# A change to a kernel

A Trainium2 kernel in raw Bass. Each change is traced through the code before it is run; then its result is given, and at the end why.

## The inputs

From the reference program:

~~~python
D_MODEL = 1024
BATCH = 1
SEQ = 1024
DEPTH = 1
N_META = 16
CHUNK = 128
Q_BLOCK = 128
PAD = CHUNK - N_META
D_SSD = 2 * D_MODEL
SSD_HEAD_DIM = 64
H_SSD = D_SSD // SSD_HEAD_DIM
SSD_GROUPS = 4
D_STATE = 128
CONV_K = 4
CONV_DIM = D_SSD + 2 * SSD_GROUPS * D_STATE
H_ATT = 16
ATT_HEAD_DIM = 64
D_ATT = H_ATT * ATT_HEAD_DIM
N_COLS = D_SSD + CONV_DIM + H_SSD + D_ATT + 3 * D_ATT + H_ATT + 2 * D_MODEL
EPS = 1e-6
PLE_DIM = 256
HEAD_DIM = 64
DIFF_HEADS = 4
DIFF_QK = 2 * HEAD_DIM
DIFF_V = 2 * HEAD_DIM
DIFF_WIDTH = DIFF_HEADS * DIFF_V
DIL_HEADS = 8
DIL_WIDTH = DIL_HEADS * HEAD_DIM
DIL_PATTERNS = ((128, 1), (512, 4), (2048, 16))
MIX_WIDTH = DIFF_WIDTH + DIL_WIDTH
NORM_EPS = 1e-6
MASK_VALUE = -1e30
IN_SPLIT_SIZES = (
    DIFF_HEADS * DIFF_QK,
    DIFF_HEADS * DIFF_QK,
    DIFF_WIDTH,
    DIL_WIDTH,
    DIL_WIDTH,
    DIL_WIDTH,
    MIX_WIDTH,
)
IN_WIDTH = sum(IN_SPLIT_SIZES)
_drawn_inputs = setup_inputs
def setup_inputs(seed=0):
    out = dict(first_inputs(seed))
    for name, value in second_inputs(seed + 1).items():
        if name != "x":
            out[name + "_2"] = value
    return out
def setup_inputs(seed=0):
    import zlib
    import numpy as np
    out = dict(_drawn_inputs(seed))
    spreads = {}
    factors = {'mix_norm_g_2': 6.635,
     'diff_q_norm_g_2': 8.0,
     'diff_k_norm_g_2': 8.0,
     'lambda_q1_2': 6.07,
     'lambda_k1_2': 4.399,
     'lambda_k2_2': 3.909,
     'diff_sub_norm_g_2': 8.0,
     'dil_q_norm_g_2': 8.0,
     'dil_k_norm_g_2': 8.0,
     'ple_norm_g_2': 8.0}
    for name, (base, spread) in spreads.items():
        noise = np.random.default_rng([zlib.crc32(name.encode()), seed]).standard_normal(out[name].shape)
        drawn = base * np.exp(spread * noise) if base else spread * noise
        out[name] = __import__('jax').numpy.asarray(drawn.astype(out[name].dtype))
    for name, factor in factors.items():
        out[name] = (out[name] * factor).astype(out[name].dtype)
    return out
~~~

## The kernel

This version passes the check below. Parts that the changes do not touch are left out, as marked.

~~~python
import concourse.bass as bass
from concourse import mybir
from contextlib import ExitStack
import math
F32 = mybir.dt.float32
F32R = mybir.dt.float32r
BF16 = mybir.dt.bfloat16
ALU = mybir.AluOpType
ACT = mybir.ActivationFunctionType
P = 128
D = 1024
T = 1024
META = 16
L = META + T
KT = D // P
CH = T // P
GROUPS, HG = 4, 8
# ... lines 18 to 21 left out
THIRDS = [(0, 348), (348, 696), (696, 1040)]
HALVES = [(META, META + 512), (META + 512, L)]
def chunk_cols(c):
    return (0, META) if c == 0 else (META + P * (c - 1), META + P * c)
USED = []
def semaphore(nc, ctx, name):
    USED.append(ctx.enter_context(nc.semaphore(name)))
    return USED[-1]
def clear_semaphores(nc):
    with nc.Block() as block:
        @block.gpsimd
        def _(pool):
            for s in USED:
                pool.sem_clear(s)
    USED.clear()
class Chain:
    def __init__(self, eng, sem, per=0, i=0):
        self.eng, self.sem, self.per, self.i, self.n = eng, sem, per, i, 0
    def step(self, ins):
        ins.then_inc(self.sem, 1)
        self.n += 1
        return self.n
    def after(self, n):
# ... lines 45 to 50 stand in the diff
        nc.tensor.matmul(out, w_hi[:, k], a_lo(k), start=False, stop=False)
        last = nc.tensor.matmul(out, w_lo[:, k], a_hi(k), start=False, stop=(k == kk - 1 and final))
    return last
class Kernel:
    def __init__(self, d, s):
        self.d, self.s = d, s
class Weights:
    def __init__(self, nc, ctx, name, raw_slots=4):
        self.nc, self.R = nc, raw_slots
        self.raw = ctx.enter_context(nc.sbuf_tensor(name + "_raw", [P, raw_slots, KT, P], F32))
        self.hi = ctx.enter_context(nc.sbuf_tensor(name + "_hi", [P, 2, KT, P], F32R))
        self.lo = ctx.enter_context(nc.sbuf_tensor(name + "_lo", [P, 2, KT, P], F32R))
        s = lambda n: semaphore(nc, ctx, name + n)
        self.loaded = [s(f"_loaded{r}") for r in range(raw_slots)]
        self.raw_free = s("_raw_free")
        self.hi_done = s("_hi_done")
        self.turns = s("_turns")
        self.ready = s("_split")
        self.used = s("_used")
    def credits_raw(self, eng):
        eng.sem_inc(self.raw_free, self.R)
    def credits_used(self, eng):
        eng.sem_inc(self.used, 2)
    def load(self, eng, i, per, n, src):
        eng.wait_ge(self.raw_free, i * per + n + 1)
        eng.dma_start(self.raw[:, n % self.R].rearrange("p k n -> p (k n)"), src).then_inc(self.loaded[n % self.R], 16)
    def split(self, eng, i, per, n):
        r = n % self.R
        eng.wait_ge(self.loaded[r], 16 * (i * (per // self.R) + n // self.R + 1))
        eng.wait_ge(self.used, i * per + n + 1)
        eng.sem_inc(self.turns, 1)
        self.nc.gpsimd.tensor_scalar(self.hi[:, n % 2], self.raw[:, r], 1.0, 1.0, ALU.mult, ALU.mult).then_inc(self.hi_done, 1)
        eng.wait_ge(self.hi_done, i * per + n + 1)
        self.nc.gpsimd.tensor_tensor(self.lo[:, n % 2], self.raw[:, r], self.hi[:, n % 2].bitcast(F32),
                                     ALU.subtract).then_inc(self.ready, 1)
        eng.wait_ge(self.ready, i * per + n + 1)
        eng.sem_inc(self.raw_free, 1)
    def wait(self, eng, i, per, n):
        eng.wait_ge(self.ready, i * per + n + 1)
def norm_phase(nc, K, name, xT, cols, pieces, gain, u_hi, u_lo):
    C = cols
    with ExitStack() as ctx:
        sq = ctx.enter_context(nc.sbuf_tensor(name + "_sq", [P, 2, C], F32))
# ... lines 94 to 100 left out
        ps = K.psum
        @block.scalar
        def _(act):
# ... lines 104 to 108 left out
            for j, (a, b) in enumerate(pieces):
                nc.scalar.activation(rt[:, a:b], ps[:, 512 * j:512 * j + b - a], ACT.Sqrt, scale=1.0 / D,
                                     bias=K.eps[:, 0:1]).then_inc(rooted, 1)
            for k in range(KT):
                act.wait_ge(scaled, k + 1)
                nc.scalar.activation(u_hi[:, k], un[:, k % 2], ACT.Copy).then_inc(hi_ok, 1)
        @block.tensor
        def _(pe):
            for k in range(KT):
                pe.wait_ge(squared, k + 1)
                for j, (a, b) in enumerate(pieces):
# ... lines 120 to 138 left out
def load_phase(nc, K, xT):
    with ExitStack() as ctx:
# ... lines 141 to 144 left out
        turned, copied = s("x_turned"), s("x_copied")
        ms = s("eps_set")
        block = ctx.enter_context(nc.Block())
        ps = K.psum
# ... lines 149 to 192 left out
def small_phase(nc, K, u_hi, u_lo, sm):
    NCH = CH + 1
    with ExitStack() as ctx:
        sb = lambda n, sh, dt=F32: ctx.enter_context(nc.sbuf_tensor(n, sh, dt))
# ... lines 197 to 210 left out
        w_in, w_split, proj, V, A, G, X, pemm, st = (s("dtf_" + n) for n in
            ["loaded", "wsplit", "projected", "dve", "act", "pool", "x", "pe", "stored"])
        block = ctx.enter_context(nc.Block())
        ps = K.psum
# ... lines 215 to 310 left out
                nc.vector.tensor_copy(sm[:, g, 2], B["sp"][:, :, h])
                ch.link(tt(sm[:, g, 3], alast[:, :, h], acs[:, :, h], ALU.subtract))
            ch.link(nc.vector.memset(onesL[:, 0:1], 1.0))
def ssd_phase(nc, K, u_hi, u_lo, sm):
    NCH, NP = CH + 1, 6 * 3
    with ExitStack() as ctx:
        sb = lambda n, sh, dt=F32: ctx.enter_context(nc.sbuf_tensor(n, sh, dt))
        W = Weights(nc, ctx, "ws", 2)
# ... lines 319 to 332 left out
        proj_ok, raw_ok, conv_ok, silu_ok = s("proj"), s("raw"), s("conv"), s("silu")
# ... lines 334 to 337 left out
        h_ok, t_ok, y_ok, y1_ok = s("h"), s("t"), s("y"), s("y1")
        b_ok, exp_ok, xst_ok = s("btok"), s("exp"), s("xst")
        u_ok, sq_ok, norm_sum, rooted, yf_ok, stored = s("u"), s("sq"), s("normsum"), s("rooted"), s("yf"), s("stored")
        dchain = s("dve_chain")
        block = ctx.enter_context(nc.Block())
        ps = K.psum
        bank = lambda n, w=512: ps[:, 512 * n:512 * n + w]
        w_src = K.d["w_ssd"].rearrange("(g n) p k -> g n p k", g=GROUPS)
        y_dst = K.s["y"].rearrange("(g f) p t -> g f p t", g=GROUPS)
# ... lines 347 to 464 left out
        def _(act):
            act.sem_inc(rooted, 2)
            with act.Fori(0, GROUPS) as g:
# ... lines 468 to 491 left out
                for h in range(2):
                    nc.scalar.activation(rms[:, 512 * h:512 * (h + 1)], bank(2 + h), ACT.Sqrt, scale=1.0 / 512,
                                         bias=K.eps[:, 0:1]).then_inc(rooted, 1)
# ... lines 495 to 498 left out
        def _(dve):
# ... lines 500 to 502 left out
            with dve.Fori(0, GROUPS) as g:
# ... lines 504 to 581 left out
                for f in range(4):
                    dve.wait_ge(zsilu, g * 4 + f + 1)
                    tt(feats[:, f, META:L], feats[:, f, META:L], z[:, f], ALU.mult).then_inc(u_ok, 1)
                dve.wait_ge(rooted, g * 2 + 4)
                ch.link(nc.vector.reciprocal(rms[:, :], rms[:, :]))
                dve.wait_ge(sq_ok, g * 4 + 4)
                for f in range(4):
                    stt(feats[:, f, META:L], feats[:, f, META:L], cpg[:, 34 + f:35 + f], rms[:, :], ALU.mult, ALU.mult).then_inc(yf_ok, 1)
                dve.wait_ge(yf_ok, g * 4 + 4)
                assert ch.n == ch.per, ch.n
def ssd_out_phase(nc, K):
    with ExitStack() as ctx:
        sb = lambda n, sh, dt=F32: ctx.enter_context(nc.sbuf_tensor(n, sh, dt))
        W = Weights(nc, ctx, "wo1", 4)
# ... lines 596 to 600 left out
        hi_ok, lo_ok, done, copied, stored = s("hi"), s("lo"), s("done"), s("copied"), [s("stored0"), s("stored1")]
        block = ctx.enter_context(nc.Block())
        ps = K.psum
# ... lines 604 to 606 left out
        def _(sp):
            W.credits_raw(sp)
            with sp.Fori(0, 2) as h:
                for k in range(16):
                    W.load(sp, h, 16, k, K.d["w_proj_ssd"][k])
            for r in range(2):
                sp.wait_ge(stored[r], 16 * 8 + 16)
        @block.gpsimd
        def _(pool):
            with pool.Fori(0, 2) as h:
# ... lines 617 to 619 left out
        def _(pe):
            W.credits_used(pe)
            with pe.Fori(0, 2) as h:
                for f in range(8):
                    pe.wait_ge(copied, h * 8 + f + 1)
                    for p in range(2):
                        W.wait(pe, h, 16, 2 * f + p)
                        if f == 0:
                            pe.wait_ge(lo_ok, h * 16 + 8 * p + 8 + 4)
                        last = gemm(nc, ps[:, 512 * (f % 4):512 * (f % 4 + 1)], W.hi[:, p], W.lo[:, p],
# ... lines 630 to 632 left out
                        pe.sem_inc(W.used, 1)
        @block.scalar
        def _(act):
            act.sem_inc(copied, 4)
            for r in range(2):
                act.sem_inc(stored[r], 16)
            with act.Fori(0, 2) as h:
                for k in range(-4, 16):
                    if k >= 0:
                        act.wait_ge(y_in[k % 4], h * 64 + 16 * (k // 4 + 1))
                        nc.scalar.activation(y_hi[:, k], yraw[:, k % 4], ACT.Copy).then_inc(hi_ok, 1)
                    if k + 4 < 16:
                        act.wait_ge(lo_ok, h * 16 + k + 5)
                        act.dma_start(yraw[:, k % 4], y_src[h, k + 4]).then_inc(y_in[k % 4], 16)
                for f in range(8):
                    act.wait_ge(done, h * 16 + 2 * f + 2)
                    act.wait_ge(stored[f % 2], h * 64 + 16 * (f // 2 + 1))
                    nc.scalar.activation(res[:, f % 2], ps[:, 512 * (f % 4):512 * (f % 4 + 1)], ACT.Copy).then_inc(copied, 1)
                    act.wait_ge(copied, h * 8 + f + 5)
                    act.dma_start(out[h, f], res[:, f % 2]).then_inc(stored[f % 2], 16)
        @block.vector
        def _(dve):
            dve.sem_inc(lo_ok, 4)
            with dve.Fori(0, 2) as h:
                for k in range(16):
                    dve.wait_ge(hi_ok, h * 16 + k + 1)
# ... lines 659 to 714 stand in the diff
            with pool.Fori(0, PAIRS) as h:
                for n in range(4):
                    W.split(pool, h, 4, n)
# ... lines 718 to 882 stand in the diff
        W = Weights(nc, ctx, "wm", 3)
        raw = sb("m_raw", [P, 2, T])
        y_hi, y_lo = sb("m_yhi", [P, KT, T], F32R), sb("m_ylo", [P, KT, T], F32R)
        pssd = sb("m_pssd", [P, 2, T])
        sg, sa = sb("m_sg", [P, T]), sb("m_sa", [P, T])
        bias = sb("m_bias", [P, 2 * KT])
        s = lambda n: semaphore(nc, ctx, "m_" + n)
        y_in, hi_ok, lo_ok, p_in = [s("yin0"), s("yin1")], s("hi"), s("lo"), [s("pin0"), s("pin1")]
        b_in, unit, sig_ok, g1_ok, g2_ok, gm, m_ok = s("bin"), s("unit"), s("sig"), s("g1"), s("g2"), s("gm"), s("m")
        stored = [s("stored0"), s("stored1")]
        block = ctx.enter_context(nc.Block())
        ps = K.psum
        w_src = K.d["w_merge"].rearrange("(g n) p k -> g n p k", n=6)
        def store(act, f):
            act.wait_ge(m_ok, f + 1)
            act.dma_start(K.s["merged"][f], pssd[:, f % 2]).then_inc(stored[f % 2], 16)
            if f + 2 < KT:
                act.wait_ge(stored[f % 2], 16 * (f // 2 + 1))
                act.dma_start(pssd[:, f % 2], K.s["pssd"][f + 2]).then_inc(p_in[f % 2], 16)
        @block.sync
        def _(sp):
            W.credits_raw(sp)
            sp.dma_start(bias[:, :], K.d["gate_bias"]).then_inc(b_in, 16)
            with sp.Fori(0, 4) as g:
                for n in range(6):
                    W.load(sp, g, 6, n, w_src[g, n])
        @block.gpsimd
        def _(pool):
            with pool.Fori(0, 4) as g:
# ... lines 912 to 914 left out
        def _(pe):
            W.credits_used(pe)
            with pe.Fori(0, 4) as g:
                for q in range(2):
                    for n in range(3):
                        W.wait(pe, g, 6, 3 * q + n)
# ... lines 921 to 926 left out
                        wl, wh = W.lo[:, (3 * q + n) % 2], W.hi[:, (3 * q + n) % 2]
                        for h in range(2):
                            if n < 2:
                                act_hi = lambda k: u_hi[:, k, META + 512 * h:META + 512 * (h + 1)]
                                act_lo = lambda k: u_lo[:, k, META + 512 * h:META + 512 * (h + 1)]
# ... lines 932 to 934 left out
                            gemm(nc, ps[:, 1024 * n + 512 * h:1024 * n + 512 * (h + 1)], wh, wl, act_hi, act_lo).then_inc(unit, 1)
                        pe.wait_ge(unit, g * 12 + 6 * q + 2 * n + 2)
                        pe.sem_inc(W.used, 1)
        @block.scalar
        def _(act):
            act.sem_inc(sig_ok, 4)
            for k in range(2):
                act.dma_start(raw[:, k], K.s["yatt"][k]).then_inc(y_in[k], 16)
                act.dma_start(pssd[:, k], K.s["pssd"][k]).then_inc(p_in[k], 16)
            for k in range(KT):
                act.wait_ge(y_in[k % 2], 16 * (k // 2 + 1))
                nc.scalar.activation(y_hi[:, k], raw[:, k % 2], ACT.Copy).then_inc(hi_ok, 1)
                if k + 2 < KT:
                    act.wait_ge(lo_ok, k + 1)
                    act.dma_start(raw[:, k % 2], K.s["yatt"][k + 2]).then_inc(y_in[k % 2], 16)
# ... lines 950 to 987 left out
def linear_phase(nc, K, name, src, w_src, dst, raw_slots=4):
    with ExitStack() as ctx:
        sb = lambda n, sh, dt=F32: ctx.enter_context(nc.sbuf_tensor(name + n, sh, dt))
        W = Weights(nc, ctx, name + "w", raw_slots)
        raw = sb("_raw", [P, 4, T])
        a_hi, a_lo = sb("_hi", [P, KT, T], F32R), sb("_lo", [P, KT, T], F32R)
# ... lines 994 to 996 left out
        ps = K.psum
# ... lines 998 to 1040 left out
def residual_phase(nc, K, o, gain, xr):
    with ExitStack() as ctx:
        sb = lambda n, sh, dt=F32: ctx.enter_context(nc.sbuf_tensor(n, sh, dt))
# ... lines 1044 to 1047 left out
        ps = K.psum
# ... lines 1049 to 1052 left out
        def _(act):
# ... lines 1054 to 1058 left out
            for h in range(2):
                nc.scalar.activation(rs[:, 512 * h:512 * (h + 1)], ps[:, 512 * h:512 * (h + 1)], ACT.Sqrt, scale=1.0 / D,
                                     bias=K.eps[:, 0:1]).then_inc(rooted, 1)
# ... lines 1062 to 1080 left out
def mixer_phase(nc, K, name, dil, u_hi, u_lo):
    NPASS, NB, NI = 4, 16, 8
    step = [(b // 8, b % 8) for b in range(NB)] if dil else [(b % 2, b // 2) for b in range(NB)]
    LEN = 2 * T - P
    NT = NB if dil else NI
    VW = 64 if dil else P
    with ExitStack() as ctx:
        sb = lambda n, sh, dt=F32: ctx.enter_context(nc.sbuf_tensor(name + n, sh, dt))
        W = Weights(nc, ctx, name + "w", 2)
        qk, vT, zT = sb("_qk", [P, 2, T]), sb("_vT", [P, T]), sb("_zT", [P, T])
        vtok = sb("_v", [P, CH, P])
        dist = sb("_dist", [P, LEN])
        count = sb("_count", [P, LEN]) if dil else None
        bias = sb("_bias", [P, 2 if dil else 1, LEN])
        slopes = sb("_slopes", [P, 8])
        par = sb("_par", [P, 3])
        S = sb("_scores", [P, 4, T])
        sq, rs = S[:, 0:2], S[:, 2:4]
        pt = sb("_pT", [P, 2, 4, P])
        otok = sb("_o", [P, CH, P])
        osq = sb("_osq", [P, P])
        yt = vT
        mx, nm, ls, rl = (sb(n, [P, NB]) for n in ("_max", "_negmax", "_sum", "_rsum"))
        oss, ors = sb("_oss", [P, NI]), sb("_ors", [P, NI])
        s = lambda n: semaphore(nc, ctx, name + n)
        par_in, proj, proj_ok, squared, summed, rooted, inv, qk_ready = (s("_" + n) for n in
            ["par", "proj", "proj_ok", "squared", "summed", "rooted", "inv", "qk_ready"])
        vturn, v_ok, bias_ok, qk_ok, ttr_ok, neg_ok, exp_ok, carried = (s("_" + n) for n in
            ["vturn", "v_ok", "bias_ok", "qk_ok", "ttr", "neg", "exp", "carried"])
        turned, pt0, pt1, pv_ok, rl_ok, part_ok, w_ok, o_ok, ss_ok, or_ok, on_ok, oturn, y_ok, stored = (s("_" + n) for n in
            ["turned", "pt0", "pt1", "pv", "rl", "part", "w", "o", "ss", "or", "on", "oturn", "y", "stored"])
        block = ctx.enter_context(nc.Block())
        ps = K.psum
        w_src = (K.d["w_dil"] if dil else K.d["w_diff"]).rearrange("(g n) p k -> g n p k", g=NPASS)
        tile0 = 4 if dil else 0
        y_dst = K.s["mix"]
        units = [(t, 512 * h, 512 * (h + 1)) for t in range(4) for h in range(2)]
# ... lines 1118 to 1135 left out
        def _(pe):
            W.credits_used(pe)
            with pe.Fori(0, NPASS) as h:
# ... lines 1139 to 1163 left out
                def scores(b):
                    j, i = step[b]
                    if b >= 2:
                        pe.wait_ge(ttr_ok, h * NB + b - 1)
                    for f in range(2):
                        last = nc.tensor.matmul(ps[:, 1024 * (b % 2) + 512 * f:1024 * (b % 2) + 512 * (f + 1)],
                                                qk[64 * j:64 * j + 64, 0, P * i:P * (i + 1)],
                                                qk[64 * j:64 * j + 64, 1, 512 * f:512 * (f + 1)], start=True, stop=True)
                    last.then_inc(qk_ok, 1)
                def turn(r, g):
                    x = 2 * r + g
                    slot = r % 4 if dil else 2 * r % 4
                    if g == 0:
                        pe.wait_ge(exp_ok if dil else w_ok, h * NT + r + 1)
                    if r >= 1:
                        pe.wait_ge(pt1 if g else pt0, h * NT + r)
                    for m in range(4):
                        last = nc.tensor.transpose(ps[:, 2048 + 512 * g + P * m:2048 + 512 * g + P * (m + 1)],
                                                   S[:, slot, 512 * g + P * m:512 * g + P * (m + 1)], K.ident[:, :])
                    last.then_inc(turned, 1)
                def values(r, g):
                    j = step[r][0] if dil else 0
                    if g == 0 and r >= 1:
                        pe.wait_ge(o_ok, h * NT + r)
                    pe.wait_ge(pt1 if g else pt0, h * NT + r + 1)
                    for m in range(4):
                        last = nc.tensor.matmul(ps[:, 3072:3072 + VW], pt[:, g, m], vtok[:, 4 * g + m, 64 * j:64 * j + VW],
                                                start=(g == 0 and m == 0), stop=(g == 1 and m == 3))
                    last.then_inc(pv_ok, 1)
# ... lines 1193 to 1230 left out
                def exps(b):
                    act.wait_ge(neg_ok, h * NB + b + 1)
                    nc.scalar.activation(S[:, b % 4], S[:, b % 4], ACT.Exp, bias=nm[:, b:b + 1],
                                         accum_out=ls[:, b:b + 1]).then_inc(exp_ok, 1)
                def copy(r, g):
                    act.wait_ge(turned, h * 2 * NT + 2 * r + g + 1)
                    if r >= 1:
                        act.wait_ge(pv_ok, h * 2 * NT + 2 * r - 1 + g)
                    nc.scalar.activation(pt[:, g].rearrange("p m n -> p (m n)"), ps[:, 2048 + 512 * g:2048 + 512 * (g + 1)],
                                         ACT.Copy).then_inc(pt1 if g else pt0, 1)
# ... lines 1241 to 1278 left out
                def biased(b):
                    j, i = step[b]
                    dve.wait_ge(qk_ok, h * NB + b + 1)
                    if b >= 4:
                        r = b - 4 if dil else b // 2 - 2
                        dve.wait_ge(turned, h * 2 * NT + 2 * r + 2)
                    dve.sem_inc(carried, 1)
                    o = T - P - P * i
                    nc.vector.tensor_tensor_reduce(out=S[:, b % 4], in0=ps[:, 1024 * (b % 2):1024 * (b % 2 + 1)],
                                                   in1=bias[:, j if dil else 0, o:o + T], scale=0.125, scalar=-3e38,
                                                   op0=ALU.add, op1=ALU.max, accum_out=mx[:, b:b + 1]).then_inc(ttr_ok, 1)
                    dve.wait_ge(ttr_ok, h * NB + b + 1)
                    nc.vector.tensor_scalar(nm[:, b:b + 1], mx[:, b:b + 1], -1.0, None, ALU.mult).then_inc(neg_ok, 1)
# ... lines 1292 to 1341 left out
        sb = lambda n, sh: ctx.enter_context(nc.sbuf_tensor("lam_" + n, sh, F32))
# ... lines 1343 to 1375 left out
        sb = lambda n, sh, dt=F32: ctx.enter_context(nc.sbuf_tensor("g_" + n, sh, dt))
        W = Weights(nc, ctx, "gw", 4)
# ... lines 1378 to 1385 left out
        gate_mm, ple_mm, sig_ok, prod_ok, sum_ok, turned, copied = (s(n) for n in
            ["gate_mm", "ple_mm", "sig", "prod", "sum", "turned", "copied"])
        stored = [s("stored0"), s("stored1")]
        block = ctx.enter_context(nc.Block())
        ps = K.psum
# ... lines 1391 to 1433 left out
            def turn(f):
                pe.wait_ge(sum_ok, f + 1)
                for h in range(2):
                    if f >= 1:
                        pe.wait_ge(copied, 2 * f + h - 1)
                    for m in range(4):
                        last = nc.tensor.transpose(ps[:, 2048 + 512 * h + P * m:2048 + 512 * h + P * (m + 1)],
                                                   xr[:, f, 512 * h + P * m:512 * h + P * (m + 1)], K.ident[:, :])
                    last.then_inc(turned, 1)
# ... lines 1443 to 1490 left out
def program(nc, d, s):
    K = Kernel(d, s)
    with ExitStack() as top:
        sb = lambda n, sh, dt=F32: top.enter_context(nc.sbuf_tensor(n, sh, dt))
        K.psum = top.enter_context(nc.psum_tensor("psum", [P, 4096], F32))
        K.ident, K.tri, K.ones = sb("ident", [P, P]), sb("tri", [P, P]), sb("ones", [P, P])
        K.identb, K.maskb = sb("identb", [P, P], BF16), sb("maskb", [P, P], BF16)
        K.eps = sb("eps", [P, 1])
        K.mask = sb("mask", [P, P])
        K.pairs = sb("pairs", [P, P])
        K.neglam, K.outgain = sb("neglam", [P, 1]), sb("outgain", [P, 1])
        K.gains = sb("gains", [P, 4 * KT])
        with ExitStack() as one:
            sb1 = lambda n, sh, dt=F32: one.enter_context(nc.sbuf_tensor(n, sh, dt))
# ... lines 1505 to 1558 left out
def kernel(**inputs):
# ... lines 1560 to 1563 left out
    I = {k: np.asarray(v) for k, v in inputs.items()}
    g = lambda n: I[n][0]
    A = {}
# ... lines 1567 to 1611 left out
    for n, a in A.items():
        a = np.ascontiguousarray(a)
        arrays["in_" + n] = a
        ins[n] = (nc.dram_tensor("in_" + n, a.shape, mb.dt.from_np(a.dtype), kind="ExternalInput").ap())
    ins["out"] = nc.dram_tensor("out_0", (1, T, D), F32, kind="ExternalOutput").ap()
# ... lines 1617 to 1625 left out
~~~

## The check

Each version is built for the chip and then run in the instruction-level simulator with its race detector on. The run must end, and the outputs must be finite and agree with the reference within bounds. A version can fail by a data race, a semaphore race, a deadlock, NaN or inf, wrong values, a read of memory that it has not written, or a refusal by the build. The simulator fills memory that was never written with NaN and refuses most reads of bytes that still belong to an earlier tile.

## Change 1, to the kernel above

~~~diff
--- before.py
+++ after.py
@@ -45,6 +45,10 @@
         self.eng.wait_ge(self.sem, self.i * self.per + n)
     def link(self, ins):
         self.after(self.step(ins))
+def gemm_k(nc, out, w_hi, w_lo, a_hi, a_lo, k, kk=KT):
+    nc.tensor.matmul(out, w_hi[:, k], a_hi, start=(k == 0), stop=False)
+    nc.tensor.matmul(out, w_hi[:, k], a_lo, start=False, stop=False)
+    return nc.tensor.matmul(out, w_lo[:, k], a_hi, start=False, stop=(k == kk - 1))
 def gemm(nc, out, w_hi, w_lo, a_hi, a_lo, kk=KT, first=True, final=True):
     for k in range(kk):
         nc.tensor.matmul(out, w_hi[:, k], a_hi(k), start=(k == 0 and first), stop=False)
@@ -659,56 +663,65 @@
                     nc.vector.tensor_tensor(y_lo[:, k], yraw[:, k % 4], y_hi[:, k].bitcast(F32), ALU.subtract).then_inc(lo_ok, 1)
 def pieces_of(n):
     return [(a, min(a + 512, n)) for a in range(0, n, 512)]
+def run_passes(eng, n, one):
+    with eng.Fori(0, n // 2 - 1) as i:
+        one(i * 2, 0, True)
+        one(i * 2 + 1, 1, True)
+    one(n - 2, 0, True)
+    one(n - 1, 1, False)
 def fox_phase(nc, K, u_hi, u_lo):
     PAIRS = ATT_H // 2
     NB = 16
     step = [(b // 8, b % 8) for b in range(NB)]
     keys = lambda i: META + P * (i + 1)
-    groups = [[(k0, min(4, i + 2 - k0)) for k0 in range(0, i + 2, 4)] for _, i in step]
-    index, d_at, a_at = {}, {}, {}
-    for b in range(NB):
-        for g in range(len(groups[b])):
-            index[b, g] = len(index)
-            if g == 1:
-                a_at[b, g] = len(a_at) + 1
-            else:
-                d_at[b, g] = len(d_at) + 1
-    NG, ND, NA = len(index), len(d_at), len(a_at)
-    order = sorted(index, key=index.get)
+    groups = [(b, k0, min(4, step[b][1] + 2 - k0)) for b in range(NB) for k0 in range(0, step[b][1] + 2, 4)]
+    NG = len(groups)
+    last_of = [max(x for x in range(NG) if groups[x][0] == b) for b in range(NB)]
+    by_act = [x % 2 == 1 for x in range(NG)]
+    n_act, n_dve = sum(by_act), NG - sum(by_act)
+    units = [(0, a, b) for a, b in HALVES] + [(1, a, b) for a, b in THIRDS] + [(2, a, b) for a, b in THIRDS] + \
+            [(3, a, b) for a, b in HALVES]
+    NU, USES, PER = len(units), len(units) + 3, len(units) + 5
+    items = [(u, k) for u in range(NU) for k in range(KT)] + [(NU + m, 0) for m in range(3)]
+    share = lambda x: items[len(items) * x // NG:len(items) * (x + 1) // NG]
     with ExitStack() as ctx:
         sb = lambda n, sh, dt=F32: ctx.enter_context(nc.sbuf_tensor(n, sh, dt))
-        W = Weights(nc, ctx, "wf", 4)
-        qT, kT, vT, zT = sb("f_qT", [P, T]), sb("f_kT", [P, L]), sb("f_vT", [P, L]), sb("f_zT", [P, T])
-        vtok = sb("f_v", [P, CH + 1, P])
-        ncb = sb("f_decay", [P, 2, L])
+        W = Weights(nc, ctx, "wf", 2)
+        qT, kT, vT, zT = sb("f_qT", [P, 2, T]), sb("f_kT", [P, 2, L]), sb("f_vT", [P, L]), sb("f_zT", [P, 2, T])
+        vtok = sb("f_v", [P, 2, CH + 1, P])
+        ncb = sb("f_decay", [P, 2, 2, L])
         S = sb("f_scores", [P, 3, L])
         pt = sb("f_pT", [P, 2, 4, P])
         otok = sb("f_o", [P, CH, P])
         yt = sb("f_y", [P, T])
-        mx, nm, ls, rl = sb("f_max", [P, NB]), sb("f_negmax", [P, NB]), sb("f_sum", [P, NB]), sb("f_rsum", [P, NB])
+        mx, nm, ls, rl = (sb(n, [P, 2, NB]) for n in ("f_max", "f_negmax", "f_sum", "f_rsum"))
         s = lambda n: semaphore(nc, ctx, "f_" + n)
-        nc_in, proj, proj_ok, vturn, v_ok = s("decay_in"), s("proj"), s("proj_ok"), s("vturn"), s("v_ok")
+        nc_in = [s("decay_in0"), s("decay_in1")]
+        mm6, free6, carried = s("bank6_full"), s("bank6_free"), s("carried")
         qk_ok, ttr_ok, neg_ok, exp_ok = s("qk"), s("biased"), s("negmax"), s("exp")
-        turned, ptd, pta, pv_ok = s("turned"), s("ptd"), s("pta"), s("pv")
-        carried = s("carried")
-        rl_ok, o_ok, oturn, y_ok, stored = s("rl"), s("o"), s("oturn"), s("y"), s("stored")
+        turned, copy_dve, copy_act, pv_ok = s("turned"), s("copy_dve"), s("copy_act"), s("pv")
+        rl_ok, o_ok, z_ok, stored = s("rl"), s("o"), s("z"), s("stored")
         block = ctx.enter_context(nc.Block())
         ps = K.psum
         sbase = lambda i: 0 if i % 2 else 1536
-        w_src = K.d["w_fox"].rearrange("(g n) p k -> g n p k", g=PAIRS)
-        nc_src = K.s["nc"].rearrange("(g j) l -> g j l", g=PAIRS)
-        units = [(0, a, b, qT[:, a - META:b - META]) for a, b in HALVES] + [(1, a, b, kT[:, a:b]) for a, b in THIRDS] + \
-                [(2, a, b, vT[:, a:b]) for a, b in THIRDS] + [(3, a, b, zT[:, a - META:b - META]) for a, b in HALVES]
-        NU = len(units)
+        TB, FB, OB = 2560, 3072, 3584
+        w_src = K.d["w_fox"].rearrange("(g n) p k -> g n p k", n=8)
+        nc_src = K.s["nc"].rearrange("(g j) l -> g j l", j=4)
+        def wait_copy(eng, p, x):
+            if by_act[x]:
+                eng.wait_ge(copy_act, p * n_act + x // 2 + 1)
+            else:
+                eng.wait_ge(copy_dve, p * n_dve + x // 2 + 1)
         @block.sync
         def _(sp):
             W.credits_raw(sp)
-            with sp.Fori(0, PAIRS) as h:
-                for n in range(4):
-                    W.load(sp, h, 4, n, w_src[h, n])
-                sp.wait_ge(ttr_ok, h * NB + NB)
-                for j in range(2):
-                    sp.dma_start(ncb[:, j], nc_src[h, j:j + 1].to_broadcast([P, L])).then_inc(nc_in, 16)
+            with sp.Fori(0, PAIRS // 2) as i:
+                for q in range(2):
+                    for n in range(4):
+                        W.load(sp, i, 8, 4 * q + n, w_src[i, 4 * q + n])
+                    sp.wait_ge(ttr_ok, i * 2 * NB + q * NB + NB)
+                    for j in range(2):
+                        sp.dma_start(ncb[:, q, j], nc_src[i, 2 * q + j:2 * q + j + 1].to_broadcast([P, L])).then_inc(nc_in[q], 16)
             sp.wait_ge(stored, 16 * PAIRS + 16)
         @block.gpsimd
         def _(pool):
@@ -718,165 +731,188 @@
         @block.tensor
         def _(pe):
             W.credits_used(pe)
-            with pe.Fori(0, PAIRS) as h:
-                pe.wait_ge(y_ok, h * 2 + 2)
-                for u, (t, a, b, _) in enumerate(units):
-                    if u == 0 or units[u - 1][0] != t:
-                        W.wait(pe, h, 4, t)
-                    if u >= 5:
-                        pe.wait_ge(proj_ok, h * NU + u - 4)
-                    gemm(nc, ps[:, 512 * (u % 5):512 * (u % 5) + b - a], W.hi[:, t % 2], W.lo[:, t % 2],
-                         lambda k: u_hi[:, k, a:b], lambda k: u_lo[:, k, a:b]).then_inc(proj, 1)
-                    if u + 1 == NU or units[u + 1][0] != t:
-                        pe.wait_ge(proj, h * NU + u + 1)
-                        pe.sem_inc(W.used, 1)
-                pe.wait_ge(proj_ok, h * NU + NU)
-                for c in range(CH + 1):
-                    a, b = (META + P * c, META + P * (c + 1)) if c < CH else (0, META)
-                    last = nc.tensor.transpose(ps[0:b - a, 2560 + P * c:2560 + P * (c + 1)], vT[:, a:b], K.ident[:, :])
-                last.then_inc(vturn, 1)
-                def scores(b):
-                    j, i = step[b]
-                    if b >= 2:
-                        pe.wait_ge(ttr_ok, h * NB + NB + b - 1)
-                    d0, d1 = META + P * i, META + P * (i + 1)
-                    for a, e in pieces_of(keys(i)):
-                        masked = d0 < e and d1 > a
-                        last = nc.tensor.matmul(ps[:, sbase(i) + a:sbase(i) + e], qT[64 * j:64 * j + 64, P * i:P * (i + 1)],
-                                                kT[64 * j:64 * j + 64, a:e], start=True, stop=not masked)
-                        if masked:
-                            x, y = max(a, d0), min(e, d1)
-                            last = nc.tensor.matmul(ps[:, sbase(i) + x:sbase(i) + y], K.identb[:, :],
-                                                    K.maskb[:, x - d0:y - d0], start=False, stop=True)
-                    last.then_inc(qk_ok, 1)
-                def turn(b, g):
-                    x = index[b, g]
-                    k0, n = groups[b][g]
-                    if g == 0:
-                        pe.wait_ge(exp_ok, h * NB + b + 1)
-                    if x >= 2:
-                        wait_copy(pe, x - 2)
-                    for m in range(n):
-                        c = 0 if k0 + m == 0 else META + P * (k0 + m - 1)
-                        last = nc.tensor.transpose(ps[:, 2560 + 512 * (x % 2) + P * m:2560 + 512 * (x % 2) + P * (m + 1)],
-                                                   S[:, b % 3, c:c + P], K.ident[:, :])
-                    last.then_inc(turned, 1)
-                def wait_copy(eng, x):
-                    if order[x] in a_at:
-                        eng.wait_ge(pta, h * NA + a_at[order[x]])
-                    else:
-                        eng.wait_ge(ptd, h * ND + d_at[order[x]])
-                def values(b, g):
-                    x = index[b, g]
-                    j, i = step[b]
-                    k0, n = groups[b][g]
-                    if g == 0 and b >= 1:
-                        pe.wait_ge(o_ok, h * NB + b)
-                    if g == 0 and b == 0:
-                        pe.wait_ge(v_ok, h * 2 + 2)
-                    wait_copy(pe, x)
-                    for m in range(n):
-                        kb = k0 + m
-                        rows, c = (META, CH) if kb == 0 else (P, kb - 1)
-                        last = nc.tensor.matmul(ps[:, 3584:3648], pt[0:rows, x % 2, m], vtok[0:rows, c, 64 * j:64 * j + 64],
-                                                start=(kb == 0), stop=(kb == i + 1))
-                    last.then_inc(pv_ok, 1)
-                scores(0)
-                scores(1)
-                pe.wait_ge(v_ok, h * 2 + 2)
-                for b in range(NB):
-                    n = len(groups[b])
-                    turn(b, 0)
-                    if n > 1:
-                        turn(b, 1)
-                    if b + 2 < NB:
-                        scores(b + 2)
-                    values(b, 0)
-                    if n > 2:
-                        turn(b, 2)
-                    if n > 1:
-                        values(b, 1)
-                    if n > 2:
-                        values(b, 2)
+            def project(p, r, item):
+                u, k = item
+                if k == 0:
+                    pe.wait_ge(free6, p * PER + u + 1)
+                if u < NU:
+                    t, a, b = units[u]
+                    if k == 0 and (u == 0 or units[u - 1][0] != t):
+                        W.wait(pe, p, 4, t)
+                    last = gemm_k(nc, ps[:, FB:FB + b - a], W.hi[:, t % 2], W.lo[:, t % 2], u_hi[:, k, a:b], u_lo[:, k, a:b], k)
+                    if k == KT - 1:
+                        last.then_inc(mm6, 1)
+                else:
+                    for c in range(4 * (u - NU), min(4 * (u - NU) + 4, CH + 1)):
+                        a, b = (META + P * c, META + P * (c + 1)) if c < CH else (0, META)
+                        last = nc.tensor.transpose(ps[0:b - a, FB + P * (c % 4):FB + P * (c % 4 + 1)], vT[:, a:b], K.ident[:, :])
+                    last.then_inc(mm6, 1)
+            def scores(p, r, b):
+                j, i = step[b]
+                pe.wait_ge(ttr_ok, p * NB + 2 * NB + b - 1)
+                if b == 0:
+                    pe.wait_ge(free6, p * PER + USES + 1)
+                d0, d1 = META + P * i, META + P * (i + 1)
+                for a, e in pieces_of(keys(i)):
+                    masked = d0 < e and d1 > a
+                    last = nc.tensor.matmul(ps[:, sbase(i) + a:sbase(i) + e], qT[64 * j:64 * j + 64, r, P * i:P * (i + 1)],
+                                            kT[64 * j:64 * j + 64, r, a:e], start=True, stop=not masked)
+                    if masked:
+                        x, y = max(a, d0), min(e, d1)
+                        last = nc.tensor.matmul(ps[:, sbase(i) + x:sbase(i) + y], K.identb[:, :],
+                                                K.maskb[:, x - d0:y - d0], start=False, stop=True)
+                last.then_inc(qk_ok, 1)
+            def turn(p, x):
+                b, k0, n = groups[x]
+                if k0 == 0:
+                    pe.wait_ge(exp_ok, p * NB + b + 1)
+                if x >= 1:
+                    wait_copy(pe, p, x - 1)
+                for m in range(n):
+                    c = 0 if k0 + m == 0 else META + P * (k0 + m - 1)
+                    last = nc.tensor.transpose(ps[:, TB + P * m:TB + P * (m + 1)], S[:, b % 3, c:c + P], K.ident[:, :])
+                last.then_inc(turned, 1)
+            def values(p, r, x):
+                b, k0, n = groups[x]
+                j, i = step[b]
+                if k0 == 0:
+                    pe.wait_ge(o_ok, p * NB + b + 1)
+                wait_copy(pe, p, x)
+                for m in range(n):
+                    kb = k0 + m
+                    rows, c = (META, CH) if kb == 0 else (P, kb - 1)
+                    last = nc.tensor.matmul(ps[:, OB:OB + 64], pt[0:rows, x % 2, m], vtok[0:rows, r, c, 64 * j:64 * j + 64],
+                                            start=(kb == 0), stop=(kb == i + 1))
+                last.then_inc(pv_ok, 1)
+            def one(p, r, more):
+                for x in range(NG):
+                    b, k0, n = groups[x]
+                    turn(p, x)
+                    if k0 == 0 and b + 2 < NB:
+                        scores(p, r, b + 2)
+                    if more:
+                        for item in share(x):
+                            project(p + 1, 1 - r, item)
+                    if x >= 1:
+                        values(p, r, x - 1)
+                values(p, r, NG - 1)
+                if more:
+                    scores(p + 1, 1 - r, 0)
+                    scores(p + 1, 1 - r, 1)
+                pe.wait_ge(o_ok, p * NB + NB + 1)
                 for hf in range(2):
-                    pe.wait_ge(o_ok, h * NB + NB)
+                    pe.wait_ge(free6, p * PER + PER + (USES if more else 0) + hf + 1)
                     for m in range(4):
-                        last = nc.tensor.transpose(ps[:, 512 * hf + P * m:512 * hf + P * (m + 1)], otok[:, 4 * hf + m], K.ident[:, :])
-                    last.then_inc(oturn, 1)
+                        last = nc.tensor.transpose(ps[:, FB + P * m:FB + P * (m + 1)], otok[:, 4 * hf + m], K.ident[:, :])
+                    last.then_inc(mm6, 1)
+            for item in items:
+                project(0, 0, item)
+            pe.sem_inc(mm6, 2)
+            scores(0, 0, 0)
+            scores(0, 0, 1)
+            run_passes(pe, PAIRS, one)
         @block.scalar
         def _(act):
-            with act.Fori(0, PAIRS) as h:
-                for u, (t, a, b, dst) in enumerate(units):
-                    act.wait_ge(proj, h * NU + u + 1)
-                    nc.scalar.activation(dst, ps[:, 512 * (u % 5):512 * (u % 5) + b - a], ACT.Silu if t == 3 else ACT.Copy).then_inc(proj_ok, 1)
-                act.wait_ge(vturn, h + 1)
-                nc.scalar.activation(vtok[:, 0:CH].rearrange("p c n -> p (c n)"), ps[:, 2560:3584], ACT.Copy).then_inc(v_ok, 1)
-                nc.scalar.activation(vtok[0:META, CH], ps[0:META, 3584:3584 + P], ACT.Copy).then_inc(v_ok, 1)
-                def exps(b):
-                    n = keys(step[b][1])
-                    act.wait_ge(neg_ok, h * NB + b + 1)
-                    nc.scalar.activation(S[:, b % 3, 0:n], S[:, b % 3, 0:n], ACT.Exp, bias=nm[:, b:b + 1],
-                                         accum_out=ls[:, b:b + 1]).then_inc(exp_ok, 1)
-                exps(0)
-                exps(1)
-                for b in range(NB):
-                    if (b, 1) in a_at:
-                        x, n = index[b, 1], groups[b][1][1]
-                        act.wait_ge(turned, h * NG + x + 1)
-                        act.wait_ge(pv_ok, h * NG + x - 1)
-                        nc.scalar.activation(pt[:, x % 2, 0:n], ps[:, 2560 + 512 * (x % 2):2560 + 512 * (x % 2) + P * n]
-                                             .rearrange("p (m n) -> p m n", n=P), ACT.Copy).then_inc(pta, 1)
-                    if b + 2 < NB:
-                        exps(b + 2)
-                act.wait_ge(y_ok, h * 2 + 4)
-                act.dma_start(K.s["yatt"][h], yt[:, :]).then_inc(stored, 16)
+            act.sem_inc(free6, 1)
+            def empty6(p, r, u):
+                act.wait_ge(mm6, p * PER + u + 1)
+                if u < NU:
+                    t, a, b = units[u]
+                    if u + 1 == NU or units[u + 1][0] != t:
+                        act.sem_inc(W.used, 1)
+                    dst = [qT[:, r, a - META:b - META], kT[:, r, a:b], vT[:, a:b], zT[:, r, a - META:b - META]][t]
+                    nc.scalar.activation(dst, ps[:, FB:FB + b - a], ACT.Copy).then_inc(free6, 1)
+                elif u < NU + 2:
+                    m = u - NU
+                    nc.scalar.activation(vtok[:, r, 4 * m:4 * m + 4].rearrange("p c n -> p (c n)"), ps[:, FB:FB + 512], ACT.Copy).then_inc(free6, 1)
+                else:
+                    nc.scalar.activation(vtok[0:META, r, CH], ps[0:META, FB:FB + P], ACT.Copy).then_inc(free6, 1)
+            def exps(p, r, b):
+                n = keys(step[b][1])
+                act.wait_ge(neg_ok, p * NB + b + 1)
+                nc.scalar.activation(S[:, b % 3, 0:n], S[:, b % 3, 0:n], ACT.Exp, bias=nm[:, r, b:b + 1],
+                                     accum_out=ls[:, r, b:b + 1]).then_inc(exp_ok, 1)
+            def one(p, r, more):
+                for x in range(NG):
+                    b, k0, n = groups[x]
+                    if by_act[x]:
+                        act.wait_ge(turned, p * NG + x + 1 + NG)
+                        if x >= 2:
+                            act.wait_ge(pv_ok, p * NG + x - 1)
+                        nc.scalar.activation(pt[:, x % 2, 0:n].rearrange("p m n -> p (m n)"), ps[:, TB:TB + P * n], ACT.Copy).then_inc(copy_act, 1)
+                    if k0 == 0 and b + 2 < NB:
+                        exps(p, r, b + 2)
+                    if more:
+                        for u, k in share(x):
+                            if k == KT - 1 or u >= NU:
+                                empty6(p + 1, 1 - r, u)
+                if more:
+                    exps(p + 1, 1 - r, 0)
+                    exps(p + 1, 1 - r, 1)
+                nc.scalar.activation(zT[:, r], zT[:, r], ACT.Silu).then_inc(z_ok, 1)
+                act.wait_ge(free6, p * PER + PER + (USES if more else 0) + 3)
+                act.dma_start(y_dst(p), yt[:, :]).then_inc(stored, 16)
+            def y_dst(p):
+                return K.s["yatt"][bass.ds(p, 1)].rearrange("a p t -> (a p) t")
+            for u in range(USES):
+                empty6(0, 0, u)
+            act.sem_inc(free6, 2)
+            act.wait_ge(free6, USES + 3)
+            exps(0, 0, 0)
+            exps(0, 0, 1)
+            run_passes(act, PAIRS, one)
         @block.vector
         def _(dve):
-            dve.sem_inc(ttr_ok, NB)
-            dve.sem_inc(y_ok, 2)
+            dve.sem_inc(ttr_ok, 2 * NB)
+            dve.sem_inc(turned, NG)
+            dve.sem_inc(o_ok, 1)
             dve.sem_inc(stored, 16)
-            with dve.Fori(0, PAIRS) as h:
-                def bias(b):
-                    j, i = step[b]
-                    n = keys(i)
-                    if b in (0, 8):
-                        dve.wait_ge(nc_in, h * 32 + 32)
-                    dve.wait_ge(qk_ok, h * NB + b + 1)
-                    if b >= 3:
-                        dve.wait_ge(turned, h * NG + index[b - 3, len(groups[b - 3]) - 1] + 1)
-                    dve.sem_inc(carried, 1)
-                    nc.vector.tensor_tensor_reduce(out=S[:, b % 3, 0:n], in0=ps[:, sbase(i):sbase(i) + n], in1=ncb[:, j, 0:n],
-                                                   scale=0.125, scalar=-3e38, op0=ALU.add, op1=ALU.max,
-                                                   accum_out=mx[:, b:b + 1]).then_inc(ttr_ok, 1)
-                    dve.wait_ge(ttr_ok, h * NB + NB + b + 1)
-                    nc.vector.tensor_scalar(nm[:, b:b + 1], mx[:, b:b + 1], -1.0, None, ALU.mult).then_inc(neg_ok, 1)
-                def copy(b, g):
-                    x, n = index[b, g], groups[b][g][1]
-                    dve.wait_ge(turned, h * NG + x + 1)
-                    if x >= 2:
-                        dve.wait_ge(pv_ok, h * NG + x - 1)
-                    nc.vector.tensor_copy(pt[:, x % 2, 0:n], ps[:, 2560 + 512 * (x % 2):2560 + 512 * (x % 2) + P * n]
-                                          .rearrange("p (m n) -> p m n", n=P)).then_inc(ptd, 1)
-                bias(0)
-                bias(1)
-                for b in range(NB):
-                    j, i = step[b]
-                    copy(b, 0)
-                    if b + 2 < NB:
-                        bias(b + 2)
-                    if (b, 2) in d_at:
-                        copy(b, 2)
-                    dve.wait_ge(exp_ok, h * NB + b + 1)
-                    nc.vector.reciprocal(rl[:, b:b + 1], ls[:, b:b + 1]).then_inc(rl_ok, 1)
-                    dve.wait_ge(rl_ok, h * NB + b + 1)
-                    dve.wait_ge(pv_ok, h * NG + index[b, len(groups[b]) - 1] + 1)
-                    nc.vector.tensor_scalar(otok[:, i, 64 * j:64 * j + 64], ps[:, 3584:3648], rl[:, b:b + 1], None,
-                                            ALU.mult).then_inc(o_ok, 1)
-                dve.wait_ge(stored, h * 16 + 16)
+            def biased(p, r, b):
+                j, i = step[b]
+                n = keys(i)
+                if b == 0:
+                    dve.wait_ge(nc_in[r], p * 16 + 32 - 16 * r)
+                dve.wait_ge(qk_ok, p * NB + b + 1)
+                dve.wait_ge(turned, p * NG + last_of[b - 3] + 1 - (NG if b < 3 else 0) + NG)
+                dve.sem_inc(carried, 1)
+                nc.vector.tensor_tensor_reduce(out=S[:, b % 3, 0:n], in0=ps[:, sbase(i):sbase(i) + n], in1=ncb[:, r, j, 0:n],
+                                               scale=0.125, scalar=-3e38, op0=ALU.add, op1=ALU.max,
+                                               accum_out=mx[:, r, b:b + 1]).then_inc(ttr_ok, 1)
+                dve.wait_ge(ttr_ok, p * NB + 2 * NB + b + 1)
+                nc.vector.tensor_scalar(nm[:, r, b:b + 1], mx[:, r, b:b + 1], -1.0, None, ALU.mult).then_inc(neg_ok, 1)
+            def one(p, r, more):
+                for x in range(NG):
+                    b, k0, n = groups[x]
+                    if not by_act[x]:
+                        dve.wait_ge(turned, p * NG + x + 1 + NG)
+                        if x >= 2:
+                            dve.wait_ge(pv_ok, p * NG + x - 1)
+                        nc.vector.tensor_copy(pt[:, x % 2, 0:n].rearrange("p m n -> p (m n)"), ps[:, TB:TB + P * n]).then_inc(copy_dve, 1)
+                    if k0 == 0 and b + 2 < NB:
+                        biased(p, r, b + 2)
+                    if x >= 1 and x - 1 == last_of[groups[x - 1][0]]:
+                        output(p, r, groups[x - 1][0])
+                output(p, r, NB - 1)
+                if more:
+                    biased(p + 1, 1 - r, 0)
+                    biased(p + 1, 1 - r, 1)
+                dve.wait_ge(stored, p * 16 + 16)
+                dve.wait_ge(z_ok, p + 1)
                 for hf in range(2):
-                    dve.wait_ge(oturn, h * 2 + hf + 1)
-                    nc.vector.tensor_tensor(yt[:, 512 * hf:512 * (hf + 1)], ps[:, 512 * hf:512 * (hf + 1)],
-                                            zT[:, 512 * hf:512 * (hf + 1)], ALU.mult).then_inc(y_ok, 1)
+                    dve.wait_ge(mm6, p * PER + PER + (USES if more else 0) + hf + 1)
+                    nc.vector.tensor_tensor(yt[:, 512 * hf:512 * (hf + 1)], ps[:, FB:FB + 512],
+                                            zT[:, r, 512 * hf:512 * (hf + 1)], ALU.mult).then_inc(free6, 1)
+            def output(p, r, b):
+                j, i = step[b]
+                dve.wait_ge(exp_ok, p * NB + b + 1)
+                nc.vector.reciprocal(rl[:, r, b:b + 1], ls[:, r, b:b + 1]).then_inc(rl_ok, 1)
+                dve.wait_ge(rl_ok, p * NB + b + 1)
+                dve.wait_ge(pv_ok, p * NG + last_of[b] + 1)
+                nc.vector.tensor_scalar(otok[:, i, 64 * j:64 * j + 64], ps[:, OB:OB + 64], rl[:, r, b:b + 1], None,
+                                        ALU.mult).then_inc(o_ok, 1)
+            biased(0, 0, 0)
+            biased(0, 0, 1)
+            run_passes(dve, PAIRS, one)
 def merge_phase(nc, K, u_hi, u_lo):
     with ExitStack() as ctx:
         sb = lambda n, sh, dt=F32: ctx.enter_context(nc.sbuf_tensor(n, sh, dt))
~~~

### Trace

1. The diff, hunk by hunk.
- Hunk 1 adds `gemm_k`: one k-slice of the three-matmul product, `start=(k == 0)`.
- Hunk 2 adds `run_passes`; `groups` becomes flat; `W` goes to 2 raw slots; `qT, kT, zT, vtok, ncb, mx, nm, ls, rl` gain a parity axis `r`; new semaphores `nc_in[2], mm6, free6, copy_dve, copy_act, z_ok`; PSUM columns TB=2560 (bank 5), FB=3072 (bank 6), OB=3584 (bank 7); the sync loop does 4 trips of 2 pairs.
- Hunk 3 rewrites PE, ACT and DVE: projections of pair p+1 are interleaved into pass p through bank 6, and Silu runs in place on `zT`.

2. Constants. With ATT_H = 16 (its definition is left out), PAIRS = 8. Groups per i = 0..7: 1,1,1,2,2,2,2,3, sum 14, so NG = 28, n_act = n_dve = 14. NU = 10, USES = 13, PER = 15, 83 items. `last_of` = 0,1,2,4,6,8,10,13,14,15,16,18,20,22,24,27.

3. Weights. `W.load(sp, i, 8, n)` waits `raw_free >= 8i+n+1`, slot n%2. `split(pool, h, 4, n)` with R=2 waits `loaded[r] >= 16*(2h + n//2 + 1)`. Global load G = 4h+n is number G//2+1 = 2h+n//2+1 on its slot, which agrees. `W.used` now comes from ACT after `act.wait_ge(mm6, p*PER+u+1)` on the last unit of each t, and that count follows the last matmul: 4 per pair, 2 credits. Split G needs `used >= G+1`, the finish of weight G-2. Closed by that mm6 wait.

4. Bank 6 handshake. `free6` starts at 1. Prologue unit u waits `free6 >= u+1`; 13 copies give 14, `act.sem_inc(free6, 2)` gives 16; `mm6` ends at 13+2 = 15. Pass 0, pair 1: PE waits `free6 >= 15+u+1`, 16 for u=0; ACT waits `mm6 >= 16`. After 13 uses mm6 = 28, free6 = 29. Output transposes wait 15+13+hf+1 = 29, 30; DVE waits mm6 29, 30; ACT's store waits 31. Last pass p=7: free6 = 121 at entry, PE waits 121, 122, ACT waits 123. All reachable.

5. Do the bare increments pass data in flight? The Trainium skill, PSUM — Partial Sum Buffer, states that a sequencer-only increment waits for dispatch of earlier instructions and not for completion. `pe.sem_inc(mm6, 2)` follows project of u=12, whose wait `free6 >= 13` means ACT finished copy u=11. The transpose of u=12 is then dispatched with `last.then_inc(mm6, 1)` pending at mm6 = 12. The bare increment can lift mm6 to 14 before that transpose completes. ACT's `act.wait_ge(mm6, 0*15+12+1)` = 13 can therefore be met either by the transpose or by the bare +2. No `pe.wait_ge(mm6, 13)` stands between them; the removed code had `pe.wait_ge(proj, h*NU+u+1)` before `pe.sem_inc(W.used, 1)`. This is a wait that different increments can meet, and behind it ACT reads `ps[0:META, FB:FB+P]` while PE writes it.

6. The same on ACT. `act.sem_inc(free6, 2)` follows the copy of u=12, with free6 possibly still at 13. ACT passed `mm6 >= 13` only. The bare +2 can give 15 while the copy into `vtok[0:META, 0, CH]` is in flight. `scores(0,0,0)` waits `free6 >= USES+1` = 14, met by the bare increment. `act.wait_ge(free6, 16)` comes after the increment and orders only ACT. So PE's wait at 14 is also ambiguous. PE's first reader of that slice, `values(0,0,0)`, comes after `turn` waits `exp_ok >= 1`, and `exps` follows ACT's wait for 16, so the data itself is covered; the semaphore ambiguity stays.

7. Scores and bias. `ttr_ok` starts at 32. `scores(p,b)` waits 16p+32+b-1: p=0, b=2 gives 33, the reduce of b=0, which frees the same `sbase`. For b=0 it gives the reduce of b=14 of the pass before (i=6, even, base 1536), matching; b=1 waits b=15 (i=7, base 0). Even i reaches 1536+912 = 2448 < 2560; odd i reaches 1040. No overlap with bank 5.

8. `ncb`. SP waits `ttr_ok >= 32i+16q+16` for pair p = 2i+q, that is 16(p-1) real reduces, all of pair p-2, the last reader of slot q. DVE waits `nc_in[r] >= 16p+32-16r`: p=0 gives 32, p=1 gives 32, p=2 gives 64, p=7 gives 128, both DMAs each time. SP order: pair p+2 loads come after the ncb of pair p+1, which needs only reduces of p-1. No cycle.

9. `S` slots. `turned` starts at 28. `biased` for b>=3 waits the last turn of b-3, same slot. For b<3, `last_of[b-3]` wraps to blocks 13,14,15 of the previous pass, with slots 1,2,0, while new b=0,1,2 use slots 0,1,2. Is slot 0 free for `biased(p+1,0)`? It waits only for block 13, but block 15 holds slot 0. It also waits `qk_ok`, and `scores(p+1,0)` is issued on PE after all turns of pass p; matmuls complete in program order, and DVE's `output(p,r,15)` waited `pv_ok` for x=27. Closed by that wait.

10. Bank 5 and `pt`. `turn(x)` waits copy x-1; for x=0, `values(NG-1)` of the pass before waited copy 27. Copy x waits `pv_ok >= 28p+x-1`, values x-2. For x=0 DVE has passed `output(15)`. For x=1 ACT waits `turned`, and turn 1 follows values 27 in PE order, so its completion covers it. Each transpose reads `S[:, slot, 0:128]` for the meta block; columns up to keys(0) = 144 are written.

11. Bank 7 and `otok`. `o_ok` starts at 1; `values` with k0=0 waits the output of b-1. In DVE order at step x, copy x precedes output of the block ending at x-1; PE runs values x-1 in step x, needing copy x-1 and an output issued at step x-1. No cycle. `otok` rewritten in pass p+1 comes after DVE's mm6 waits.

12. `zT` and `vT`. Silu on `zT[:, r]` in pass 0 follows `act.wait_ge(free6, 16)`; in later passes it follows the `free6` wait closing the previous pass. `zT[:, 1-r]` is rewritten after that same wait covered DVE's multiplies. `vT` transposes wait `free6 >= p*PER+11`, after its copies. `gemm_k` keeps one group open in bank 6 while other `start=True` matmuls hit banks 0-4, 5 and 7 only.

13. Space. Raw slots shrink by 8 KiB; `qT`, `zT` add 4096 each, `kT` 4160, `vtok` 4608, `ncb` 8320: net about 17 KiB. The outer allocations are left out, so the total cannot be formed.

14. Weighing. The counts balance and no deadlock appears. The first fault met is in the prologue: `pe.sem_inc(mm6, 2)` unordered against the pending completion of unit 12, so ACT's wait at 13 can be met by either increment; `act.sem_inc(free6, 2)` repeats the pattern. It is structural on every schedule. The bank 6 data race is its consequence and ranks second. The forecast is a semaphore race.

Verdict before the run: it fails with a semaphore race (chance of passing: 14 in 100).

### Result

The version failed with a semaphore race.

~~~text
SemaphoreRace: Activation (I-7084) waits for semaphore $199 f_bank6_full >= 13, which can be met by PE (I-4595) (incremented it to 13) and also by PE (I-4596) (incremented it to 15): on hardware the wait may pass after either.
~~~

## Trying a fix

Step 5 found this fault: ACT's wait for `f_bank6_full` >= 13 can be met by unit 12's transpose, to 13, or by `pe.sem_inc(mm6, 2)`, reported to 15. PE must first wait for 13. Step 6's `act.sem_inc(free6, 2)` has the same slip and needs 14 first.

~~~diff
--- before.py
+++ after.py
@@ -808,4 +808,5 @@
             for item in items:
                 project(0, 0, item)
+            pe.wait_ge(mm6, USES)
             pe.sem_inc(mm6, 2)
             scores(0, 0, 0)
@@ -857,4 +858,5 @@
             for u in range(USES):
                 empty6(0, 0, u)
+            act.wait_ge(free6, USES + 1)
             act.sem_inc(free6, 2)
             act.wait_ge(free6, USES + 3)
~~~

Each bare increment now comes after every increment that the waits at 13 and 14 count, so neither can be met early. The totals stay 15 and 16, and both new waits need only work already issued, so no cycle arises. No storage is added. The remaining risk is a fault in the steady passes that the prologue's failure hid; the counts for banks 5 to 7, the score slots and the parity buffers look closed. Chance of passing: 80 in 100.

The patched version passed the check.

The run confirms the two waits together and the counts of the later passes in the simulator; the patched version was not run on a chip. The patch cures the fault. It gives up no overlap of the passes, since both waits stand in the prologue. "PE must first wait for 13" is too strong: a wait on `free6` for 14 would also do, once ACT's padding is ordered. The `free6` hunk was not run alone.

## Why change 1 failed

The Trainium skill, PSUM — Partial Sum Buffer, states that an increment on a sequencer-only instruction waits only for dispatch of earlier instructions. Padding that a consumer's wait does not count, but that can meet it in place of a counted increment, is therefore safe only when it is ordered after that wait or after the increments which that wait counts.

On a chip ACT could then copy `ps[0:META, FB:FB + P]` while PE writes it; the same page says that raises a collision error and gives wrong reads (not run).

The removed code had no such padding; its bare `pe.sem_inc(W.used, 1)` was protected by `pe.wait_ge(proj, h * NU + u + 1)`.

The trace in hindsight. Step 5 decided it and holds. Step 6's second fault, `act.sem_inc(free6, 2)` ahead of its wait, was not reported by the failing run and was not run alone; the patched version does not have it. Step 2 rested on the left-out `ATT_H`, taken as 16; step 13 left the space total unformed. The first result settles that the build accepted the space, and the patched version's pass bears out the counts of steps 3, 4 and 7 to 12 in the simulator.

To carry over. When a pipelined rewrite pads a semaphore with a bare `sem_inc` to align counts, take each wait on that semaphore which does not count the padding but which the padding can meet in place of a counted increment, and check that the padding is ordered after that wait or after the increments which it counts, directly or through another engine's handshake; otherwise the padding can meet the wait before the data lands.
